# A change to a kernel

A Trainium2 kernel in raw Bass for eight cores. Each change is traced through the code before it is run; then its result is given, and at the end why.

## The inputs

From the reference program:

~~~python
D_MODEL = 1024
BATCH = 4
SEQ = 4096
DEPTH = 1
CTX_LEN = 256
GRID_W = 64
HG_HEADS = 8
HG_HEAD_DIM = 128
HG_WIDTH = HG_HEADS * HG_HEAD_DIM
CONV_WIDTH = 1024
CONV_K = 3
MIX_WIDTH = HG_WIDTH + CONV_WIDTH
HG_COLS = 5 * HG_WIDTH
CONV_COLS = 4 * CONV_WIDTH
IN_COLS = HG_COLS + CONV_COLS
CHUNK = 64
EPS = 1e-6
def setup_inputs(seed: int = 0) -> dict:
    key = jax.random.key(seed)
    ks = jax.random.split(key, 13)
    f32 = jnp.float32
    x = jax.random.normal(ks[0], (BATCH, SEQ, D_MODEL), f32)
    c = jax.random.normal(ks[1], (BATCH, D_MODEL), f32)
    ctx = jax.random.normal(ks[2], (BATCH, CTX_LEN, D_MODEL), f32)
    c_ctx = jax.random.normal(ks[3], (D_MODEL,), f32)
    norm_w = 1.0 + 0.02 * jax.random.normal(ks[4], (DEPTH, D_MODEL), f32)
    w_ada = 0.5 * D_MODEL ** -0.5 * jax.random.normal(ks[5], (DEPTH, D_MODEL, 3 * D_MODEL), f32)
    b_ada = 0.02 * jax.random.normal(ks[6], (DEPTH, 3 * D_MODEL), f32)
    w_in = D_MODEL ** -0.5 * jax.random.normal(ks[7], (DEPTH, D_MODEL, IN_COLS), f32)
    hg_lb_logits = 0.1 * jax.random.normal(ks[8], (2, DEPTH + 1, HG_WIDTH), f32)
    hg_onorm_w = 1.0 + 0.02 * jax.random.normal(ks[9], (DEPTH, HG_HEAD_DIM), f32)
    conv_w = CONV_K ** -0.5 * jax.random.normal(ks[10], (DEPTH, CONV_K, CONV_WIDTH), f32)
    w_out = MIX_WIDTH ** -0.5 * jax.random.normal(ks[11], (DEPTH, MIX_WIDTH, D_MODEL), f32)
    final_norm_w = 1.0 + 0.02 * jax.random.normal(ks[12], (D_MODEL,), f32)
    return {'x': x, 'c': c, 'ctx': ctx, 'c_ctx': c_ctx, 'norm_w': norm_w, 'w_ada': w_ada,
            'b_ada': b_ada, 'w_in': w_in, 'hg_lb_logits': hg_lb_logits, 'hg_onorm_w': hg_onorm_w,
            'conv_w': conv_w, 'w_out': w_out, 'final_norm_w': final_norm_w}
~~~

## The kernel

This version passes the check below. Parts that the changes do not touch are left out, as marked.

~~~python
import numpy as np
from contextlib import ExitStack
import concourse.bass as bass
import concourse.mybir as mybir
from concourse.bass_utils import run_bass_kernel_spmd
F32 = mybir.dt.float32
BF16 = mybir.dt.bfloat16
AF = mybir.ActivationFunctionType
ALU = mybir.AluOpType
EPS = 1e-6
class Cfg:
    def __init__(self, D=1024, NH=8, NCC=8, T_OWN=2048, T_PRE=2048, T_CTX=256, GRID_W=64):
        self.D, self.NH, self.NCC = D, NH, NCC
        self.T_OWN, self.T_PRE, self.T_CTX, self.GRID_W = T_OWN, T_PRE, T_CTX, GRID_W
        self.KD = D // 128
        self.NM = NH + NCC
        self.HALF = min(512, D)
        self.NHALF = D // self.HALF
FULL = Cfg()
def build(cfg):
    D, NH, NCC, KD, NM = cfg.D, cfg.NH, cfg.NCC, cfg.KD, cfg.NM
    T_OWN, T_PRE, T_CTX = cfg.T_OWN, cfg.T_PRE, cfg.T_CTX
    HALF, NHALF = cfg.HALF, cfg.NHALF
    NBO, NBP = T_OWN // 512, T_PRE // 512
    NCO, NCX = T_OWN // 128, T_CTX // 128
    GW = cfg.GRID_W
    nc = bass.Bass("TRN2", target_bir_lowering=False)
    dt = lambda n, s, k="ExternalInput": nc.dram_tensor(n, s, F32, kind=k).ap()
    x_pre, x_own, x_ctx = dt("x_pre", [T_PRE, D]), dt("x_own", [T_OWN, D]), dt("x_ctx", [T_CTX, D])
    cvec_d = dt("cvec", [128, KD * 2])
    wss_d = dt("w_ss", [KD, 128, 2 * D])
# ... lines 32 to 44 left out
    out_d = dt("out", [T_OWN, D], "ExternalOutput")
    pe, act, dve, pool, sp = nc.tensor, nc.scalar, nc.vector, nc.gpsimd, nc.sync
    with ExitStack() as es:
        names = """d_lbl d_misc d_fw d_c d_ss0 d_ss1 d_ss2 d_ss3 d_ga d_gb d_x0 d_x1 d_x2 d_x3 d_x4 d_x5 d_x6 d_x7
            d_pa0 d_pa1 d_pa2 d_pa3 d_pa4 d_pa5 d_pa6 d_pa7 d_zb
            d_wh0 d_wh1 d_wc0 d_wc1 d_wo0 d_wo1 d_wo2 d_wo3 d_xr0 d_xr1 d_xr2 d_out0 d_out1 d_out2
            g_const g_ones v_lb a_lb a_c v_c p_ada a_row v_row p_mT v_mod a_sqx a_ln a_rstd g_xs p_xT a_ev v_ev
            p_z a_sg p_v v_v a_f v_E g_cy v_kh p_kT v_kt p_P v_S v_rep p_ga v_gate
            p_gt p_g p_z0 p_z1 p_q p_h p_v2 p_cg p_one p_bg p_kT2 p_PF p_PG p_AT p_o p_out
            a_sgt a_sgg a_kt a_s0 a_s1 a_ln2 a_q a_hs a_sq a_v a_rF a_rG a_ep a_en a_rl a_rs a_fsq a_fln a_frs
            v_k v_c1 v_c2 v_t2 v_t3 v_sil v_fin v_UF v_UG v_m v_sc2 v_mr v_sF v_sG v_u v_yt v_ot
            g_bb g_q g_yc g_SF g_SG g_y g_acc g_yx""".split()
        S = {n: es.enter_context(nc.semaphore(n)) for n in names}
        sb = lambda st, n, s, d=F32: st.enter_context(nc.sbuf_tensor("s_" + n, s, d))
# ... lines 59 to 74 left out
        pb = [es.enter_context(nc.psum_tensor(f"pb{i}", [128, 512], F32)) for i in range(8)]
        stP = ExitStack()
        NXT = 8
        xt = [sb(stP, f"xt{i}", [128, D]) for i in range(NXT)]
# ... lines 79 to 81 left out
        W = sb(stP, "W", [128, 4 * 2 * D])
        junk = sb(stP, "junk", [128, D], BF16)
# ... lines 84 to 87 left out
        wss = [W[:, i * 2 * D:(i + 1) * 2 * D] for i in range(4)]
# ... lines 89 to 94 left out
        preps = [("pre", 3), ("pre", 2), ("own", 3), ("pre", 1), ("own", 2), ("pre", 0), ("own", 1), ("ctx", 0), ("own", 0)]
        NPREP = len(preps)
        prep_tiles = [NCX if k == "ctx" else 4 for k, b in preps]
        tile0 = [sum(prep_tiles[:p]) for p in range(NPREP)]
        NT = sum(prep_tiles)
        prep_of = [p for p in range(NPREP) for i in range(prep_tiles[p])]
        ssq = sb(stP, "ssq", [128, NT]); rstd = sb(stP, "rstd", [128, NT])
        prep_of_pre = {b: p for p, (k, b) in enumerate(preps) if k == "pre"}
        P_CTX = [p for p, (k, b) in enumerate(preps) if k == "ctx"][0]
        def hT_dest(p, j):
            kind, b = preps[p]
            if kind == "own":
                return hT_own[:, b, j, :]
            return hTc[:, j, :] if kind == "ctx" else hTp[(NBP - 1 - b) % 2][:, j, :]
# ... lines 109 to 111 left out
        NJ = len(jobs)
        NJP = NBP * NH
        def vidx(n):
            return n if n < NJP else NJP + (n - NJP) // 2
        def last_job(i):
            return i if i < NJP else NJP + 2 * (i - NJP) + 1
        def xT_groups(n):
            if n >= NJP:
                return []
            g, i = n // 4, n % 4
            return [(g + 1, 2 * i), (g + 1, 2 * i + 1)]
        def consts_pool(e):
            def step(inst):
                return inst.then_inc(S["g_const"], 1)
            step(e.memset(ident_f[:], 0.0))
            e.wait_ge(S["g_const"], 1)
            step(e.affine_select(out=ident_f[:], in_=ident_f[:], pattern=[[-1, 128]], compare_op=ALU.not_equal,
                                 fill=1.0, base=0, channel_multiplier=1))
            e.wait_ge(S["g_const"], 2)
            step(e.tensor_copy(out=ident_b[:], in_=ident_f[:]))
            step(e.memset(maskA, 1.0))
            step(e.memset(maskB, 1.0))
            step(e.memset(scanmask[:], 1.0))
            step(e.memset(ones_b[:], 1.0))
            e.wait_ge(S["g_const"], 7)
            step(e.affine_select(out=maskA, in_=maskA, pattern=[[1, 128]], compare_op=ALU.is_ge,
                                 fill=0.0, base=0, channel_multiplier=-1))
            step(e.affine_select(out=maskB, in_=maskB, pattern=[[-1, 128]], compare_op=ALU.is_ge,
                                 fill=0.0, base=0, channel_multiplier=1))
            step(e.memset(scanmask[:].rearrange("p (c t) -> p c t", t=65)[:, :, 0:1], 0.0))
        first = [pb[6], pb[7], pb[0], pb[1], pb[3], pb[4], pb[5], pb[6]]
        mrow = W[0:2, 0:2 * D]
        def stageP_sp(e):
            e.dma_start(out=cv[:].rearrange("p a b -> p (a b)"), in_=cvec_d[:, :]).then_inc(S["d_c"], 16)
            def load_ss(c):
                if c >= 4:
                    e.wait_ge(S["p_ada"], c - 3)
                e.dma_start(out=wss[c % 4], in_=wss_d[c, :, :]).then_inc(S[f"d_ss{c % 4}"], 16)
            def load_xt(xi):
                p = prep_of[xi]
                kind, b = preps[p]
                xd = {"pre": x_pre, "own": x_own, "ctx": x_ctx}[kind]
                row = (4 * b + xi - tile0[p]) * 128
                if xi >= NXT:
                    e.wait_ge(S["p_xT"], KD * (prep_of[xi - NXT] + 1))
                e.dma_start(out=xt[xi % NXT][:], in_=xd[row:row + 128, :]).then_inc(S[f"d_x{xi % NXT}"], 16)
            load_ss(0)
            load_ss(1)
            load_ss(2)
            load_ss(3)
            e.dma_start(out=lbl[:].rearrange("p a b c -> p (a b c)"), in_=lbl_d[:, :]).then_inc(S["d_lbl"], 16)
            e.dma_start(out=onw[:], in_=onw_d[:, :]).then_inc(S["d_misc"], 16)
            e.dma_start(out=convw[:].rearrange("p a b -> p (a b)"), in_=convw_d[:, :]).then_inc(S["d_misc"], 16)
            e.dma_start(out=normw[:], in_=normw_d[:, :]).then_inc(S["d_misc"], 16)
            e.dma_start(out=badafm[:], in_=badafm_d[:, :]).then_inc(S["d_misc"], 16)
            for xi in range(4):
                load_xt(xi)
            for c in range(4, KD):
                load_ss(c)
            e.dma_start(out=gate_bc[:], in_=badag_d[:, :]).then_inc(S["d_gb"], 16)
            for xi in range(4, NT):
                load_xt(xi)
        def job_keysT(e, n):
            h, d, hT, N, k, own = jobs[n]
            tb = pb[3][:, :].bitcast(BF16)
            e.wait_ge(S["v_kh"], n + 1)
            if n > 0:
                e.wait_ge(S["v_kt"], n)
            for i in range(N // 128):
                tr = e.transpose(out=tb[:, i * 128:(i + 1) * 128], in_=khat[n % 3][:, i * 128:(i + 1) * 128], identity=ident_b[:])
            tr.then_inc(S["p_kT"], 1)
        def job_outer(e, n):
            h, d, hT, N, k, own = jobs[n]
            e.wait_ge(S["v_kt"], n + 1)
            e.wait_ge(S["v_v"], vidx(n) + 1)
            bank = pb[(4 if d == 0 else 6) + h // 4]
            for i in range(N // 128):
                opens = i == 0 and h % 4 == 0 and (d == 1 or k == 0)
                closes = i == N // 128 - 1 and k == NBP and h % 4 == 3
                mm = e.matmul(bank[:, (h % 4) * 128:(h % 4 + 1) * 128], lhsT=kts[n % 2][:, i, :], rhs=vt[vidx(n) % 3][:, i, :],
                              start=opens, stop=closes)
            mm.then_inc(S["p_P"], 1)
        def stageP_pe(e):
            def xT(p, j, bank):
                G = prep_tiles[p]
                for i in range(G):
                    tr = e.transpose(out=bank[:, i * 128:(i + 1) * 128], in_=xt[(tile0[p] + i) % NXT][:, j * 128:(j + 1) * 128],
                                     identity=ident_f[:])
                tr.then_inc(S["p_xT"], 1)
            def ada(c):
                e.wait_ge(S[f"d_ss{c % 4}"], 16 * (c // 4 + 1))
                for g in range(4):
                    mm = e.matmul(pb[2 + g][0:2, :], lhsT=sc2[:, c, :], rhs=wss[c % 4][:, g * 512:(g + 1) * 512],
                                  start=(c == 0), stop=(c == KD - 1))
                mm.then_inc(S["p_ada"], 1)
            def rows_to_columns():
                for col in range(2 * KD):
                    g = col // 4
                    e.wait_ge(S["a_row" if g % 2 == 0 else "v_row"], g // 2 + 1)
                    tr = e.transpose(out=pb[2][:, 2 * col:2 * col + 2], in_=mrow[:, col * 128:(col + 1) * 128], identity=ident_f[0:2, 0:2])
                tr.then_inc(S["p_mT"], 1)
            e.wait_ge(S["v_c"], 1)
            for c in range(KD - 2):
                ada(c)
            e.wait_ge(S["g_xs"], 4)
            e.wait_ge(S["g_const"], 3)
            for j in range(4):
                xT(0, j, first[j])
            ada(KD - 2)
            ada(KD - 1)
            rows_to_columns()
            for j in range(4, 7):
                xT(0, j, first[j])
            e.wait_ge(S["a_ev"], 1)
            xT(0, 7, first[7])
            for n in range(NJ):
                h, d, hT, N, k, own = jobs[n]
                if k == 0:
                    e.wait_ge(S[f"d_pa{h}"], 16)
                if k < NBP and h == 0:
                    e.wait_ge(S["a_ev"], 4 * (prep_of_pre[NBP - 1 - k] + 1))
                    e.wait_ge(S["v_ev"], 4 * (prep_of_pre[NBP - 1 - k] + 1))
                if n == NJP:
                    e.wait_ge(S["a_ev"], 4 * NPREP)
                    e.wait_ge(S["v_ev"], 4 * NPREP)
                    e.wait_ge(S["d_zb"], 16)
                if n >= 2:
                    e.wait_ge(S["a_sg"], n - 1)
                for j in range(KD):
                    mm = e.matmul(pb[n % 2][:, 0:N], lhsT=wpa[:, h, 0, j, :] if d == 0 else wzb[:, h, j, :], rhs=hT[:, j, 0:N],
                                  start=(j == 0), stop=(j == KD - 1))
                mm.then_inc(S["p_z"], 1)
                if n >= 3:
                    job_outer(e, n - 3)
                for p, j in xT_groups(n):
                    if j == 0:
                        e.wait_ge(S["g_xs"], tile0[p] + prep_tiles[p])
                    if j % 2 == 0:
                        e.wait_ge(S["a_ev"], 4 * p + j // 2)
                    else:
                        e.wait_ge(S["v_ev"], 4 * p + j // 2)
                    xT(p, j, pb[6 + j % 2])
                if own:
# ... lines 255 to 263 left out
        def evict_args(p, j):
            which = 1 if preps[p][0] == "ctx" else 0
            return which, prep_tiles[p] * 128
        def stageP_act(e):
            def squares(p, i):
                xi = tile0[p] + i
                e.wait_ge(S[f"d_x{xi % NXT}"], 16 * (xi // NXT + 1))
                if xi > 0:
                    e.wait_ge(S["a_sqx"], xi)
                e.activation(out=junk[:], in_=xt[xi % NXT][:], func=AF.Square, accum_out=ssq[:, xi:xi + 1]).then_inc(S["a_sqx"], 1)
            def rstds(p):
                c0, c1 = tile0[p], tile0[p] + prep_tiles[p]
                e.wait_ge(S["a_sqx"], c1)
                e.activation(out=rstd[:, c0:c1], in_=ssq[:, c0:c1], func=AF.Ln, scale=1.0 / D, bias=EPS).then_inc(S["a_ln"], 1)
                e.wait_ge(S["a_ln"], p + 1)
                e.activation(out=rstd[:, c0:c1], in_=rstd[:, c0:c1], func=AF.Exp, scale=-0.5).then_inc(S["a_rstd"], 1)
            def evict(p, j, bank):
                which, N = evict_args(p, j)
                e.wait_ge(S["p_xT"], KD * p + j + 1)
                e.activation(out=hT_dest(p, j), in_=bank[:, 0:N], func=AF.Identity,
                             scale=gvec[:, j, which:which + 1], bias=modsb[:, j, which:which + 1]).then_inc(S["a_ev"], 1)
            e.wait_ge(S["d_c"], 16)
            e.activation(out=csg[:], in_=cv[:], func=AF.Sigmoid).then_inc(S["a_c"], 1)
            e.wait_ge(S["v_lb"], 1)
            e.activation(out=oml[:], in_=lbd[:], func=AF.Sigmoid, scale=-1.0).then_inc(S["a_lb"], 1)
            for i in range(4):
                squares(0, i)
            rstds(0)
            for i in range(4):
                squares(1, i)
            rstds(1)
            e.wait_ge(S["p_ada"], KD)
            for g in (0, 2):
                e.activation(out=mrow[:, g * 512:(g + 1) * 512], in_=pb[2 + g][0:2, :], func=AF.Copy).then_inc(S["a_row"], 1)
            e.wait_ge(S["v_mod"], 2)
            for j in range(0, KD, 2):
                evict(0, j, first[j])
            e.wait_ge(S["v_lb"], 2)
            e.wait_ge(S["g_ones"], 5)
            for n in range(NJ):
                h, d, hT, N, k, own = jobs[n]
                e.wait_ge(S["p_z"], n + 1)
                if n >= 2:
                    e.wait_ge(S["v_kh"], n - 1)
                    e.wait_ge(S["v_E"], n - 1)
                    if n - 2 < NJP:
                        e.wait_ge(S["g_cy"], n - 1)
                e.activation(out=sgp[n % 2][:, 0:N], in_=pb[n % 2][:, 0:N], func=AF.Sigmoid, scale=-1.0).then_inc(S["a_sg"], 1)
                e.wait_ge(S["a_sg"], n + 1)
                f0 = 1 if d == 1 else 513 - N
                e.activation(out=fp[n % 2][:, f0:f0 + N], in_=sgp[n % 2][:, 0:N], func=AF.Identity,
                             scale=noml[:, d, h:h + 1], bias=1.0).then_inc(S["a_f"], 1)
                for p, j in xT_groups(n):
                    if j % 2 == 0:
                        evict(p, j, pb[6])
                g, i = n // 4, n % 4
                if g + 2 < NPREP:
                    if i in (1, 2):
                        for x in range(2 * i - 2, min(2 * i, prep_tiles[g + 2])):
                            squares(g + 2, x)
                    if i == 2:
                        rstds(g + 2)
        def stageP_dve(e):
            def evict(p, j, bank):
                which, N = evict_args(p, j)
                e.wait_ge(S["p_xT"], KD * p + j + 1)
                e.tensor_scalar(out=hT_dest(p, j), in0=bank[:, 0:N], scalar1=gvec[:, j, which:which + 1],
                                scalar2=modsb[:, j, which:which + 1], op0=ALU.mult, op1=ALU.add).then_inc(S["v_ev"], 1)
            def keys_copy(n):
                N = jobs[n][3]
                e.wait_ge(S["p_kT"], n + 1)
                if n >= 2:
                    e.wait_ge(S["p_P"], n - 1)
                e.tensor_copy(out=kts[n % 2][:, 0:N // 128, :],
                              in_=pb[3][:, :].bitcast(BF16)[:, 0:N].rearrange("p (a b) -> p a b", b=128)).then_inc(S["v_kt"], 1)
            def keys(n):
                h, d, hT, N, k, own = jobs[n]
                e.wait_ge(S["v_E"], n + 1)
                if n >= 3:
                    e.wait_ge(S["p_kT"], n - 2)
                e.scalar_tensor_tensor(out=khat[n % 3][:, 0:N], in0=sgp[n % 2][:, 0:N], scalar=oml[:, d, h:h + 1],
                                       in1=Ep[n % 2][:, 0:N], op0=ALU.mult, op1=ALU.mult).then_inc(S["v_kh"], 1)
            def scan(n):
                h, d, hT, N, k, own = jobs[n]
                e.wait_ge(S["a_f"], n + 1)
                if d == 0:
                    if 0 < k:
                        e.wait_ge(S["g_cy"], NH * (k - 1) + h + 1)
                    e.tensor_tensor_scan(out=Ep[n % 2][:, 0:N][:, ::-1], data0=fp[n % 2][:, 514 - N:514][:, ::-1], data1=ones512[:, 0:N],
                                         initial=carry[:, h:h + 1] if k > 0 else 1.0, op0=ALU.mult, op1=ALU.mult).then_inc(S["v_E"], 1)
                else:
                    e.tensor_tensor_scan(out=Ep[n % 2][:, 0:N], data0=fp[n % 2][:, 0:N], data1=ones512[:, 0:N], initial=1.0,
                                         op0=ALU.mult, op1=ALU.mult).then_inc(S["v_E"], 1)
            e.wait_ge(S["a_c"], 1)
            e.tensor_tensor(out=sc2[:], in0=cv[:], in1=csg[:], op=ALU.mult).then_inc(S["v_c"], 1)
            e.wait_ge(S["d_lbl"], 16)
            e.tensor_tensor(out=lbd[:], in0=lbl[:, :, 0, :], in1=lbl[:, :, 1, :], op=ALU.subtract).then_inc(S["v_lb"], 1)
            e.wait_ge(S["a_lb"], 1)
            e.tensor_scalar(out=noml[:], in0=oml[:], scalar1=-1.0, scalar2=None, op0=ALU.mult).then_inc(S["v_lb"], 1)
            e.wait_ge(S["p_ada"], KD)
            for g in (1, 3):
                e.tensor_copy(out=mrow[:, g * 512:(g + 1) * 512], in_=pb[2 + g][0:2, :]).then_inc(S["v_row"], 1)
            e.wait_ge(S["d_misc"], 64)
            e.wait_ge(S["p_mT"], 1)
            e.tensor_tensor(out=modsb[:], in0=pb[2][:, 0:4 * KD].rearrange("p (a b) -> p a b", b=2),
                            in1=badafm[:].rearrange("p (a o) -> p a o", o=1).to_broadcast([128, 2 * KD, 2]),
                            op=ALU.add).then_inc(S["v_mod"], 1)
            e.wait_ge(S["v_mod"], 1)
            e.scalar_tensor_tensor(out=gvec[:], in0=modsb[:, KD:2 * KD, :], scalar=1.0,
                                   in1=normw[:].rearrange("p (a o) -> p a o", o=1).to_broadcast([128, KD, 2]),
                                   op0=ALU.add, op1=ALU.mult).then_inc(S["v_mod"], 1)
            e.wait_ge(S["v_mod"], 2)
            for j in range(1, KD, 2):
                evict(0, j, first[j])
            e.wait_ge(S["g_ones"], 5)
            for n in range(NJ):
                h, d, hT, N, k, own = jobs[n]
# ... lines 381 to 389 left out
                if own:
                    i = vidx(n)
                    e.wait_ge(S["p_v"], i + 1)
                    if i >= 3:
                        e.wait_ge(S["p_P"], last_job(i - 3) + 1)
                    e.tensor_copy(out=vt[i % 3][:, 0:N // 128, :], in_=pb[2][:, 0:N].rearrange("p (a b) -> p a b", b=128)).then_inc(S["v_v"], 1)
            keys_copy(NJ - 3)
            scan(NJ - 1)
# ... lines 398 to 401 left out
            for d in range(2):
                for g in range(2):
                    e.tensor_copy(out=Sst[:, 8 * g:8 * g + 8, :].rearrange("p (h d) c -> p d h c", d=2)[:, d],
                                  in_=pb[4 + 2 * d + g][:, :].rearrange("p (h c) -> p h c", c=128)).then_inc(S["v_S"], 1)
        def stageP_pool(e):
            def load_pa(h):
                e.dma_start(out=wpa[:, h].rearrange("p a b c -> p (a b c)"), in_=wpa_d[h, :, :], max_dma_last_dim=4096).then_inc(S[f"d_pa{h}"], 16)
            def scale(p):
                e.wait_ge(S["a_rstd"], p + 1)
                for i in range(prep_tiles[p]):
                    xi = tile0[p] + i
                    e.tensor_scalar(out=xt[xi % NXT][:], in0=xt[xi % NXT][:], scalar1=rstd[:, xi:xi + 1], scalar2=0.0,
                                    op0=ALU.mult, op1=ALU.add).then_inc(S["g_xs"], 1)
            e.wait_ge(S["p_ada"], KD - 3)
            load_pa(0)
            scale(0)
            e.wait_ge(S["p_ada"], KD - 1)
            load_pa(1)
            scale(1)
            e.wait_ge(S["p_ada"], KD)
            load_pa(2)
            load_pa(3)
            e.memset(ones512, 1.0).then_inc(S["g_ones"], 1)
            for i in range(2):
                e.memset(fp[i][:, 0:1], 1.0).then_inc(S["g_ones"], 1)
                e.memset(fp[i][:, 513:514], 1.0).then_inc(S["g_ones"], 1)
            for n in range(NJP):
                h, d, hT, N, k, own = jobs[n]
                e.wait_ge(S["v_E"], n + 1)
                e.tensor_tensor(out=carry[:, h:h + 1], in0=Ep[n % 2][:, 0:1], in1=fp[n % 2][:, 1:2], op=ALU.mult).then_inc(S["g_cy"], 1)
                g, i = n // 4, n % 4
                if n + 4 < NH:
                    load_pa(n + 4)
                if n == 8:
                    e.dma_start(out=W[:, 4 * D:8 * D].bitcast(BF16), in_=wzb_d[:, :], max_dma_last_dim=4096).then_inc(S["d_zb"], 16)
                if i == 2 and g + 2 < NPREP:
                    scale(g + 2)
                if n == 12:
                    e.dma_start(out=wh[0][:], in_=whd_d[0, :, :], max_dma_last_dim=4096).then_inc(S["d_wh0"], 16)
                if n == 16:
# ... lines 442 to 446 left out
        def after_stageP(e):
            e.wait_ge(S["p_P"], NJ)
            e.wait_ge(S["a_ev"], 4 * NPREP)
            e.wait_ge(S["v_ev"], 4 * NPREP)
        stP.close()
        U1 = NH * NBO
# ... lines 453 to 456 left out
        BB = sb(es, "BB", [128, 2, 524])
        EP = sb(es, "EP", [128, 2, 512])
        EN = sb(es, "EN", [128, 2, 512])
# ... lines 460 to 470 left out
        UF = sb(es, "UF", [128, 2, 128]); UG = sb(es, "UG", [128, 3, 128])
# ... lines 472 to 474 left out
        PRJ = pb[0:4]
        KT = pb[4][:, :].bitcast(BF16)
        PP, AT, OO = pb[5], pb[6], pb[7]
        NS = U1 + 5
        NE = U1 + 1
        HB = 261
        def lf_view(k):
            return BB[:, k, 0:2 * HB + 2].rearrange("p (h s) -> p h s", s=HB + 1)[:, :, 0:260].rearrange("p h (c t) -> p h c t", t=65)[:, :, :, 0:64]
        def b_view(k, d):
            return BB[:, k, 1 - d:1 - d + 2 * HB].rearrange("p (h s) -> p h s", s=HB)[:, :, 0:260].rearrange("p h (c t) -> p h c t", t=65)[:, :, :, 0:64]
        def b_col(k, base):
            return BB[:, k, base:base + 260].rearrange("p (c t) -> p c t", t=65)[:, :, 0] if base + 260 <= 524 else \
                BB[:, k, base - 64:base + 196].rearrange("p (c t) -> p c t", t=65)[:, :, 64]
        def by_half(ap):
            return ap.rearrange("p (c h t) -> p h c t", h=2, t=64)
        def blk1(n):
            return n % 4 if (n // 4) % 2 else 3 - n % 4
        def blk2(t):
            return 3 - t % 4 if (t // 4) % 2 else t % 4
        def dF(hd):
            return 0 if hd % 2 else 1
        def unit_of(t):
            return 4 * (t // 4) + 3 - t % 4
        def order(d, b):
            return [4 * b + k for k in (range(4) if d == 0 else range(3, -1, -1))]
        ring, ring_at = [], {}
        for s in range(NS):
            n, m, t = s, s - 1, s - 4
            kinds = []
            if s < NE:
                P1, CV = n < U1, 0 <= m < U1
                kinds = [("gt", m)] * CV + [("g", n)] * P1 + [("z0", n)] * P1 + [("z1", n)] * P1 + [("q", n)] * P1 + \
                    [("h", m)] * CV + [("v", n)] * P1 + [("cg", m)] * CV + [("one", t)] * (t >= 0) + [("bg", m)] * CV
            else:
                for x in range(8):
                    kinds.append(("out", 8 * (s - NE) + x))
# ... lines 511 to 517 left out
        def bank_of(kind, i):
            return PRJ[ring_at[(kind, i)] % 4]
        def take_bank(e, kind, i):
            r = ring_at[(kind, i)]
            if r >= 4:
                was, idx = ring[r - 4]
                e.wait_ge(S[freed_by[was]], idx + 1)
            return PRJ[r % 4]
# ... lines 526 to 536 left out
        MORD = list(range(NH - 1)) + list(range(NH, NM)) + [NH - 1]
        wga = [ymixT[:, (4 + j) if j < 4 else (8 + j), :].bitcast(F32) for j in range(KD)]
        screp = ymixT[:, 11, :].bitcast(F32).rearrange("p (j c) -> p j c", j=KD)
        def stageC_pe(e):
            def gate_ada(j):
                for hf in range(NHALF):
                    mm = e.matmul((AT if hf == 0 else OO)[:, :], lhsT=screp[:, j, :], rhs=wga[j][:, hf * HALF:(hf + 1) * HALF],
                                  start=(j == 0), stop=(j == KD - 1))
                mm.then_inc(S["p_ga"], 1)
            def proj(kind, i, w, b):
                bank = take_bank(e, kind, i)
                for j in range(KD):
                    mm = e.matmul(bank[:, :], lhsT=w[:, j, :], rhs=hT_own[:, b, j, :], start=(j == 0), stop=(j == KD - 1))
                mm.then_inc(S["p_" + kind], 1)
# ... lines 551 to 564 left out
            def outer_G(n, t):
                e.wait_ge(S["a_kt"], t + 4)
                e.wait_ge(S["v_UF"], min(4 * n, 4 * U1))
                for x in range(4):
                    mm = e.matmul(PP[:, x * 128:(x + 1) * 128], lhsT=kt[:, x, :], rhs=vh[:, 4 * blk2(t) + x, :], start=True, stop=True)
                mm.then_inc(S["p_PG"], 1)
            def outer_F(n, t):
                e.wait_ge(S["a_kt"], n + 1)
                e.wait_ge(S["a_v"], n + 1)
                if t >= 0:
                    e.wait_ge(S["v_UG"], 4 * t + 4)
                if n > 0:
                    e.wait_ge(S["v_UF"], 4 * n)
                for x in range(4):
                    mm = e.matmul(PP[:, x * 128:(x + 1) * 128], lhsT=kt[:, 4 + x, :], rhs=vh[:, 4 * blk1(n) + x, :], start=True, stop=True)
                mm.then_inc(S["p_PF"], 1)
            def scores(t, p):
                e.wait_ge(S["v_k"], 2 * unit_of(t) + 2)
                e.wait_ge(S["g_q"], 2 * unit_of(t) + 2)
                if 2 * t + p > 0:
                    e.wait_ge(S["v_m"], 2 * t + p)
                for x in range(2):
                    c = 4 * blk2(t) + 2 * p + x
                    for d in range(2):
                        mm = e.matmul(AT[:, (2 * x + d) * 128:(2 * x + d + 1) * 128], lhsT=kh[:, d, c * 128:(c + 1) * 128],
                                      rhs=qh[:, d, c * 128:(c + 1) * 128], start=True, stop=True)
                mm.then_inc(S["p_AT"], 1)
            def heads_out(t):
                hd, dG = t // 4, 1 - dF(t // 4)
                e.wait_ge(S["v_m"], 2 * t + 2)
                e.wait_ge(S["g_SF"], 4 * (unit_of(t) + 1))
                if t > 0:
                    e.wait_ge(S["v_fin"], t)
                for k, c in enumerate(order(dG, blk2(t))):
                    x = c % 4
                    o = OO[:, x * 128:(x + 1) * 128]
                    cs = slice(c * 128, (c + 1) * 128)
                    e.matmul(o, lhsT=vh[:, c, :], rhs=am[:, x // 2, x % 2, 0, :], start=True, stop=False)
                    e.matmul(o, lhsT=vh[:, c, :], rhs=am[:, x // 2, x % 2, 1, :], start=False, stop=False)
                    e.matmul(o, lhsT=SpF[:, c, :], rhs=qh[:, 1 - dG, cs], start=False, stop=False)
                    e.wait_ge(S["g_SG"], 4 * t + k + 1)
                    mm = e.matmul(o, lhsT=SpG[:, k, :], rhs=qh[:, dG, cs], start=False, stop=True)
                mm.then_inc(S["p_o"], 1)
            def sumsq(t):
                bank = take_bank(e, "one", t)
                e.wait_ge(S["a_sq"], t + 1)
                e.matmul(bank[:, :], lhsT=ones_b[:], rhs=sq, start=True, stop=True).then_inc(S["p_one"], 1)
# ... lines 612 to 624 left out
            for s in range(NE):
# ... lines 626 to 670 left out
                    heads_out(t)
                if CV:
                    proj("cg", m, wv[:, 2], bm)
                if t >= 0:
                    sumsq(t)
                if CV:
                    proj("bg", m, wv[:, 1], bm)
                if 1 <= s <= 3:
                    if s == 1:
                        e.wait_ge(S["d_ga"], 16 * KD)
                        e.wait_ge(S["v_rep"], 1)
                        e.wait_ge(S["v_S"], 4)
# ... lines 683 to 712 left out
        def stageC_act(e):
            after_stageP(e)
            def keys_copy(s, n, t):
                e.wait_ge(S["p_kT2"], s)
                if n > 0 and s > 1:
                    e.wait_ge(S["p_PF"], min(n, U1))
                if t > 0:
                    e.wait_ge(S["p_PG"], t)
                lo, hi = (0 if t >= 0 else 4), (8 if n < U1 else 4)
                e.activation(out=kt[:, lo:hi, :], in_=KT[:, lo * 128:hi * 128].rearrange("p (a b) -> p a b", b=128), func=AF.Copy).then_inc(S["a_kt"], 1)
            def squares(t):
                e.wait_ge(S["p_o"], t + 1)
                if t > 0:
                    e.wait_ge(S["p_one"], t)
                e.wait_ge(S["g_yc"], min(t + 3, U1))
                e.activation(out=sq, in_=OO[:, :], func=AF.Square).then_inc(S["a_sq"], 1)
            def rstd_heads(t):
                e.wait_ge(S["p_one"], t + 1)
                if t > 0:
                    e.wait_ge(S["g_y"], t)
                e.activation(out=rs[:], in_=bank_of("one", t)[:, :], func=AF.Ln, scale=1.0 / 128, bias=EPS).then_inc(S["a_rl"], 1)
                e.wait_ge(S["a_rl"], t + 1)
                e.activation(out=rs[:], in_=rs[:], func=AF.Exp, scale=-0.5).then_inc(S["a_rs"], 1)
# ... lines 736 to 807 left out
            def rstd_rows(p):
                i, k = tiles[p], p % 3
                e.wait_ge(S["g_yx"], p + 1)
                if p == 0:
                    e.wait_ge(S["p_bg"], U1)
                e.activation(out=junk3, in_=yt[k], func=AF.Square, accum_out=fs[:, 0, p:p + 1]).then_inc(S["a_fsq"], 1)
                e.wait_ge(S["a_fsq"], p + 1)
                e.activation(out=fs[:, 1, p:p + 1], in_=fs[:, 0, p:p + 1], func=AF.Ln, scale=1.0 / D, bias=EPS).then_inc(S["a_fln"], 1)
                e.wait_ge(S["a_fln"], p + 1)
                e.activation(out=fs[:, 2, p:p + 1], in_=fs[:, 1, p:p + 1], func=AF.Exp, scale=-0.5).then_inc(S["a_frs"], 1)
# ... lines 818 to 865 left out
            def mask_scores(t, p):
                e.wait_ge(S["p_AT"], 2 * t + p + 1)
                if t > 0:
                    e.wait_ge(S["p_o"], t)
                e.tensor_tensor(out=am[:, p].rearrange("p x d c -> p x (d c)"), in0=AT[:, :].rearrange("p (x y) -> p x y", x=2),
                                in1=mask2[:].rearrange("p (o a) b -> p o (a b)", o=1).to_broadcast([128, 2, 256]),
                                op=ALU.mult).then_inc(S["v_m"], 1)
            def finish(t):
                e.wait_ge(S["a_rs"], t + 1)
                e.scalar_tensor_tensor(out=rs[:], in0=OO[:, :], scalar=onw[:, 0:1], in1=rs[:], op0=ALU.mult, op1=ALU.mult).then_inc(S["v_fin"], 1)
            def keys(n):
                hd = n // 4
                if n >= 4:
                    e.wait_ge(S["p_AT"], 2 * (n - 4) + 2)
                    e.wait_ge(S["p_kT2"], n)
                for k in range(2):
                    d = dF(hd) if k == 0 else 1 - dF(hd)
                    e.wait_ge(S["a_en"], 2 * n + k + 1)
                    e.scalar_tensor_tensor(out=kh[:, d, blk1(n) * 512:(blk1(n) + 1) * 512], in0=sg[:, k, :],
                                           scalar=oml[:, d, hd:hd + 1], in1=EP[:, k, :] if d == 1 else EN[:, k, :],
                                           op0=ALU.mult, op1=ALU.mult).then_inc(S["v_k"], 1)
# ... lines 887 to 890 left out
                e.tensor_tensor(out=cgt[m % 2][:], in0=bank_of("bg", m)[:, :], in1=cgt[m % 2][:], op=ALU.mult).then_inc(S["v_t3"], 1)
# ... lines 892 to 953 left out
                    e.tensor_tensor(out=u[:], in0=bank_of("cg", m)[:, :], in1=u[:], op=ALU.mult).then_inc(S["v_u"], 1)
                if P1:
                    keys(n)
            def gated(p, hf):
                q = 2 * p + hf
                e.wait_ge(S["p_out"], q + 1)
                if hf == 0 and p >= 3:
                    e.wait_ge(S["v_ot"], p - 2)
                e.tensor_tensor(out=yt[p % 3][:, hf * HALF:(hf + 1) * HALF], in0=bank_of("out", q)[:, 0:HALF],
                                in1=gate_bc[:, hf * HALF:(hf + 1) * HALF], op=ALU.mult).then_inc(S["v_yt"], 1)
            def scaled(p):
                if p == 0:
                    e.wait_ge(S["d_fw"], 16)
                if p < 3:
                    e.wait_ge(S["p_bg"], U1)
                e.wait_ge(S["a_frs"], p + 1)
                if p >= 3:
                    e.wait_ge(S[f"d_out{p % 3}"], 16 * (p // 3))
                e.scalar_tensor_tensor(out=ot[p % 3], in0=yt[p % 3], scalar=fs[:, 2, p:p + 1], in1=fw_bc,
                                       op0=ALU.mult, op1=ALU.mult).then_inc(S["v_ot"], 1)
# ... lines 974 to 1005 left out
            def load_wh(hd):
                e.dma_start(out=wh[hd % 2][:], in_=whd_d[hd, :, :], max_dma_last_dim=4096).then_inc(S[f"d_wh{hd % 2}"], 16)
            def load_wc(cc):
                e.dma_start(out=wc[cc % 2][:], in_=wcv_d[cc, :, :], max_dma_last_dim=4096).then_inc(S[f"d_wc{cc % 2}"], 16)
            def load_wo(g):
                e.dma_start(out=wog[g], in_=wout_d[:, 4 * g * D:4 * (g + 1) * D], max_dma_last_dim=4096).then_inc(S[f"d_wo{g}"], 16)
# ... lines 1012 to 1038 left out
            def gate_out(t):
                hd, tk = t // 4, slice(blk2(t) * 512, (blk2(t) + 1) * 512)
                e.wait_ge(S["v_fin"], t + 1)
                e.tensor_tensor(out=ymixT[:, hd, tk], in0=rs[:], in1=ymixT[:, hd, tk], op=ALU.mult).then_inc(S["g_y"], 1)
            def conv_out(m):
                tk = slice(blk1(m) * 512, (blk1(m) + 1) * 512)
                e.wait_ge(S["v_t3"], m + 1)
                e.wait_ge(S["v_c2"], m + 1)
                e.tensor_tensor(out=ymixT[:, NH + m // 4, tk], in0=acc[:], in1=cgt[m % 2][:], op=ALU.mult).then_inc(S["g_yc"], 1)
            def queries(n):
                hd, b = n // 4, blk1(n)
                e.wait_ge(S["v_k"], 2 * n + 2)
                e.wait_ge(S["a_q"], n + 1)
                if n >= 4:
                    e.wait_ge(S["p_o"], n - 3)
                for k in range(2):
                    d = dF(hd) if k == 0 else 1 - dF(hd)
                    e.tensor_tensor(out=qh[:, d, b * 512:(b + 1) * 512], in0=qf[:],
                                    in1=EP[:, k, :] if d == 0 else EN[:, k, :], op=ALU.mult).then_inc(S["g_q"], 1)
# ... lines 1058 to 1092 left out
            def residual(p):
                e.wait_ge(S["v_yt"], 2 * p + 2)
                e.wait_ge(S[f"d_xr{p % 3}"], 16 * (p // 3 + 1))
                e.tensor_tensor(out=yt[p % 3], in0=yt[p % 3], in1=xr[p % 3], op=ALU.add).then_inc(S["g_yx"], 1)
# ... lines 1097 to 1117 left out
            def load_x(p):
                i = tiles[p]
                if p >= 3:
                    e.wait_ge(S["g_yx"], p - 2)
                elif p < 2:
                    e.wait_ge(S["p_bg"], U1 - 4)
                else:
                    e.wait_ge(S["g_q"], 2 * U1)
                e.dma_start(out=xr[p % 3], in_=x_own[i * 128:(i + 1) * 128, :]).then_inc(S[f"d_xr{p % 3}"], 16)
# ... lines 1127 to 1142 left out
def host_prep(cfg, inp, b, s, HGW, CW):
    D, NH, NCC, KD, NM = cfg.D, cfg.NH, cfg.NCC, cfg.KD, cfg.NM
# ... lines 1145 to 1178 left out
    def grp(off):
        return w[:, off:off + 128].reshape(KD, 128, 128).transpose(1, 0, 2)
# ... lines 1181 to 1200 left out
def assemble(cfg, results, B, SEQ):
    out = np.empty((B, SEQ, cfg.D), np.float32)
    for b in range(B):
        for s in range(2):
            r = results[b * 2 + s]["out"]
            if s == 0:
                out[b, :cfg.T_OWN] = r[::-1]
            else:
                out[b, cfg.T_PRE:] = r
    return out
_NC_CACHE = {}
def kernel(**inputs):
    cfg = FULL
    inp = {k: np.asarray(v) for k, v in inputs.items()}
    B, SEQ, _ = inp["x"].shape
    assert B * 2 == 8 and SEQ == cfg.T_OWN + cfg.T_PRE
    if "nc" not in _NC_CACHE:
        _NC_CACHE["nc"] = build(cfg)
    nc = _NC_CACHE["nc"]
    in_maps = [host_prep(cfg, inp, b, s, 1024, 1024) for b in range(B) for s in range(2)]
    res = run_bass_kernel_spmd(nc, in_maps, core_ids=list(range(8)))
    return assemble(cfg, res.results, B, SEQ)
~~~

## The check

Each version is built for the chip and then run in the instruction-level simulator with its race detector on. The run must end, and the outputs must be finite and agree with the reference within bounds. A version can fail by a data race, a semaphore race, a deadlock, NaN or inf, wrong values, a read of memory that it has not written, or a refusal by the build. The simulator fills memory that was never written with NaN and refuses most reads of bytes that still belong to an earlier tile.

## Change 1, to the kernel above

~~~diff
--- before.py
+++ after.py
@@ -45,10 +45,10 @@
     out_d = dt("out", [T_OWN, D], "ExternalOutput")
     pe, act, dve, pool, sp = nc.tensor, nc.scalar, nc.vector, nc.gpsimd, nc.sync
     with ExitStack() as es:
-        names = """d_lbl d_misc d_fw d_c d_ss0 d_ss1 d_ss2 d_ss3 d_ga d_gb d_x0 d_x1 d_x2 d_x3 d_x4 d_x5 d_x6 d_x7
+        names = """d_lbl d_misc d_fw d_c d_ss0 d_ss1 d_ss2 d_ss3 d_ga d_gb d_x0 d_x1 d_x2 d_x3 d_x4 d_x5 d_x6 d_x7 d_x8 d_x9 d_x10 d_x11 d_sa0 d_sa1 d_sa2 d_sa3
             d_pa0 d_pa1 d_pa2 d_pa3 d_pa4 d_pa5 d_pa6 d_pa7 d_zb
             d_wh0 d_wh1 d_wc0 d_wc1 d_wo0 d_wo1 d_wo2 d_wo3 d_xr0 d_xr1 d_xr2 d_out0 d_out1 d_out2
-            g_const g_ones v_lb a_lb a_c v_c p_ada a_row v_row p_mT v_mod a_sqx a_ln a_rstd g_xs p_xT a_ev v_ev
+            g_const g_ones v_lb a_lb a_c v_c p_ada v_row p_mT v_mod a_sqx a_ln a_rstd g_xs p_xT a_ev v_ev
             p_z a_sg p_v v_v a_f v_E g_cy v_kh p_kT v_kt p_P v_S v_rep p_ga v_gate
             p_gt p_g p_z0 p_z1 p_q p_h p_v2 p_cg p_one p_bg p_kT2 p_PF p_PG p_AT p_o p_out
             a_sgt a_sgg a_kt a_s0 a_s1 a_ln2 a_q a_hs a_sq a_v a_rF a_rG a_ep a_en a_rl a_rs a_fsq a_fln a_frs
@@ -98,6 +98,20 @@
         tile0 = [sum(prep_tiles[:p]) for p in range(NPREP)]
         NT = sum(prep_tiles)
         prep_of = [p for p in range(NPREP) for i in range(prep_tiles[p])]
+        homes = [xt[i][:] for i in range(NXT)] + [W[:, (4 + i) * D:(5 + i) * D] for i in range(4)]
+        set_of = {0: [0, 1, 2, 3], 1: [4, 5, 6, 7], 2: [8, 9, 10, 11], 3: [0, 1, 2, 3], 4: [4, 5, 6, 7], 5: [8, 9, 10, 11],
+                  6: [0, 1, 2, 3], 7: [4, 5], 8: [6, 7, 0, 1]}
+        home = [set_of[p][i] for p in range(NPREP) for i in range(prep_tiles[p])]
+        PREP_W = 5
+        nth_at = [home[:xi + 1].count(home[xi]) for xi in range(NT)]
+        last_at = [max([prep_of[y] for y in range(xi) if home[y] == home[xi]], default=-1) for xi in range(NT)]
+        xT_at = {p: 2 + 4 * (p - 1) if p < 8 else 28 for p in range(1, NPREP)}
+        sq_at = {}
+        for p in range(1, NPREP):
+            sq_at[p] = [xT_at[p] - 3 + i // 2 for i in range(prep_tiles[p])]
+        sq_at[7] = [xT_at[7] - 3] * 2
+        sq_at[8] = [25, 25, 27, 27]
+        rstd_at = {p: max(sq_at[p]) for p in sq_at}
         ssq = sb(stP, "ssq", [128, NT]); rstd = sb(stP, "rstd", [128, NT])
         prep_of_pre = {b: p for p, (k, b) in enumerate(preps) if k == "pre"}
         P_CTX = [p for p, (k, b) in enumerate(preps) if k == "ctx"][0]
@@ -116,10 +130,11 @@
         def last_job(i):
             return i if i < NJP else NJP + 2 * (i - NJP) + 1
         def xT_groups(n):
-            if n >= NJP:
-                return []
-            g, i = n // 4, n % 4
-            return [(g + 1, 2 * i), (g + 1, 2 * i + 1)]
+            out = []
+            for p in range(1, NPREP):
+                per = 4 if preps[p][0] == "ctx" else 2
+                out += [(p, j) for j in range(KD) if xT_at[p] + j // per == n]
+            return out
         def consts_pool(e):
             def step(inst):
                 return inst.then_inc(S["g_const"], 1)
@@ -146,26 +161,34 @@
             def load_ss(c):
                 if c >= 4:
                     e.wait_ge(S["p_ada"], c - 3)
-                e.dma_start(out=wss[c % 4], in_=wss_d[c, :, :]).then_inc(S[f"d_ss{c % 4}"], 16)
+                if c == 0:
+                    for g in range(4):
+                        e.dma_start(out=wss[0][:, g * 512:(g + 1) * 512], in_=wss_d[0, :, g * 512:(g + 1) * 512]).then_inc(S[f"d_sa{g}"], 16)
+                else:
+                    e.dma_start(out=wss[c % 4], in_=wss_d[c, :, :]).then_inc(S[f"d_ss{c % 4}"], 16)
             def load_xt(xi):
                 p = prep_of[xi]
                 kind, b = preps[p]
                 xd = {"pre": x_pre, "own": x_own, "ctx": x_ctx}[kind]
                 row = (4 * b + xi - tile0[p]) * 128
-                if xi >= NXT:
-                    e.wait_ge(S["p_xT"], KD * (prep_of[xi - NXT] + 1))
-                e.dma_start(out=xt[xi % NXT][:], in_=xd[row:row + 128, :]).then_inc(S[f"d_x{xi % NXT}"], 16)
+                if last_at[xi] >= 0:
+                    e.wait_ge(S["p_xT"], KD * (last_at[xi] + 1))
+                elif home[xi] >= NXT:
+                    e.wait_ge(S["p_ada"], KD)
+                e.dma_start(out=homes[home[xi]], in_=xd[row:row + 128, :]).then_inc(S[f"d_x{home[xi]}"], 16)
             load_ss(0)
             load_ss(1)
             load_ss(2)
+            load_xt(0)
             load_ss(3)
             e.dma_start(out=lbl[:].rearrange("p a b c -> p (a b c)"), in_=lbl_d[:, :]).then_inc(S["d_lbl"], 16)
             e.dma_start(out=onw[:], in_=onw_d[:, :]).then_inc(S["d_misc"], 16)
             e.dma_start(out=convw[:].rearrange("p a b -> p (a b)"), in_=convw_d[:, :]).then_inc(S["d_misc"], 16)
             e.dma_start(out=normw[:], in_=normw_d[:, :]).then_inc(S["d_misc"], 16)
             e.dma_start(out=badafm[:], in_=badafm_d[:, :]).then_inc(S["d_misc"], 16)
-            for xi in range(4):
-                load_xt(xi)
+            load_xt(1)
+            load_xt(2)
+            load_xt(3)
             for c in range(4, KD):
                 load_ss(c)
             e.dma_start(out=gate_bc[:], in_=badag_d[:, :]).then_inc(S["d_gb"], 16)
@@ -195,30 +218,31 @@
             def xT(p, j, bank):
                 G = prep_tiles[p]
                 for i in range(G):
-                    tr = e.transpose(out=bank[:, i * 128:(i + 1) * 128], in_=xt[(tile0[p] + i) % NXT][:, j * 128:(j + 1) * 128],
+                    tr = e.transpose(out=bank[:, i * 128:(i + 1) * 128], in_=homes[home[tile0[p] + i]][:, j * 128:(j + 1) * 128],
                                      identity=ident_f[:])
                 tr.then_inc(S["p_xT"], 1)
             def ada(c):
-                e.wait_ge(S[f"d_ss{c % 4}"], 16 * (c // 4 + 1))
+                if c > 0:
+                    e.wait_ge(S[f"d_ss{c % 4}"], 16 * (c // 4 + (c % 4 > 0)))
                 for g in range(4):
+                    if c == 0:
+                        e.wait_ge(S[f"d_sa{g}"], 16)
                     mm = e.matmul(pb[2 + g][0:2, :], lhsT=sc2[:, c, :], rhs=wss[c % 4][:, g * 512:(g + 1) * 512],
                                   start=(c == 0), stop=(c == KD - 1))
                 mm.then_inc(S["p_ada"], 1)
             def rows_to_columns():
                 for col in range(2 * KD):
-                    g = col // 4
-                    e.wait_ge(S["a_row" if g % 2 == 0 else "v_row"], g // 2 + 1)
+                    if col % 4 == 0:
+                        e.wait_ge(S["v_row"], col // 4 + 1)
                     tr = e.transpose(out=pb[2][:, 2 * col:2 * col + 2], in_=mrow[:, col * 128:(col + 1) * 128], identity=ident_f[0:2, 0:2])
                 tr.then_inc(S["p_mT"], 1)
             e.wait_ge(S["v_c"], 1)
-            for c in range(KD - 2):
+            for c in range(KD):
                 ada(c)
             e.wait_ge(S["g_xs"], 4)
             e.wait_ge(S["g_const"], 3)
             for j in range(4):
                 xT(0, j, first[j])
-            ada(KD - 2)
-            ada(KD - 1)
             rows_to_columns()
             for j in range(4, 7):
                 xT(0, j, first[j])
@@ -228,7 +252,7 @@
                 h, d, hT, N, k, own = jobs[n]
                 if k == 0:
                     e.wait_ge(S[f"d_pa{h}"], 16)
-                if k < NBP and h == 0:
+                if k < NBP and h == 0 and n > 0:
                     e.wait_ge(S["a_ev"], 4 * (prep_of_pre[NBP - 1 - k] + 1))
                     e.wait_ge(S["v_ev"], 4 * (prep_of_pre[NBP - 1 - k] + 1))
                 if n == NJP:
@@ -238,6 +262,8 @@
                 if n >= 2:
                     e.wait_ge(S["a_sg"], n - 1)
                 for j in range(KD):
+                    if n == 0:
+                        e.wait_ge(S["a_ev" if j % 2 == 0 else "v_ev"], j // 2 + 1)
                     mm = e.matmul(pb[n % 2][:, 0:N], lhsT=wpa[:, h, 0, j, :] if d == 0 else wzb[:, h, j, :], rhs=hT[:, j, 0:N],
                                   start=(j == 0), stop=(j == KD - 1))
                 mm.then_inc(S["p_z"], 1)
@@ -267,10 +293,10 @@
         def stageP_act(e):
             def squares(p, i):
                 xi = tile0[p] + i
-                e.wait_ge(S[f"d_x{xi % NXT}"], 16 * (xi // NXT + 1))
+                e.wait_ge(S[f"d_x{home[xi]}"], 16 * nth_at[xi])
                 if xi > 0:
                     e.wait_ge(S["a_sqx"], xi)
-                e.activation(out=junk[:], in_=xt[xi % NXT][:], func=AF.Square, accum_out=ssq[:, xi:xi + 1]).then_inc(S["a_sqx"], 1)
+                e.activation(out=junk[:], in_=homes[home[xi]], func=AF.Square, accum_out=ssq[:, xi:xi + 1]).then_inc(S["a_sqx"], 1)
             def rstds(p):
                 c0, c1 = tile0[p], tile0[p] + prep_tiles[p]
                 e.wait_ge(S["a_sqx"], c1)
@@ -289,15 +315,11 @@
             for i in range(4):
                 squares(0, i)
             rstds(0)
-            for i in range(4):
-                squares(1, i)
-            rstds(1)
-            e.wait_ge(S["p_ada"], KD)
-            for g in (0, 2):
-                e.activation(out=mrow[:, g * 512:(g + 1) * 512], in_=pb[2 + g][0:2, :], func=AF.Copy).then_inc(S["a_row"], 1)
             e.wait_ge(S["v_mod"], 2)
             for j in range(0, KD, 2):
                 evict(0, j, first[j])
+            for i in range(2):
+                squares(1, i)
             e.wait_ge(S["v_lb"], 2)
             e.wait_ge(S["g_ones"], 5)
             for n in range(NJ):
@@ -316,13 +338,12 @@
                 for p, j in xT_groups(n):
                     if j % 2 == 0:
                         evict(p, j, pb[6])
-                g, i = n // 4, n % 4
-                if g + 2 < NPREP:
-                    if i in (1, 2):
-                        for x in range(2 * i - 2, min(2 * i, prep_tiles[g + 2])):
-                            squares(g + 2, x)
-                    if i == 2:
-                        rstds(g + 2)
+                for p in range(1, NPREP):
+                    for x in range(prep_tiles[p]):
+                        if sq_at[p][x] == n:
+                            squares(p, x)
+                    if rstd_at[p] == n:
+                        rstds(p)
         def stageP_dve(e):
             def evict(p, j, bank):
                 which, N = evict_args(p, j)
@@ -361,7 +382,7 @@
             e.wait_ge(S["a_lb"], 1)
             e.tensor_scalar(out=noml[:], in0=oml[:], scalar1=-1.0, scalar2=None, op0=ALU.mult).then_inc(S["v_lb"], 1)
             e.wait_ge(S["p_ada"], KD)
-            for g in (1, 3):
+            for g in range(4):
                 e.tensor_copy(out=mrow[:, g * 512:(g + 1) * 512], in_=pb[2 + g][0:2, :]).then_inc(S["v_row"], 1)
             e.wait_ge(S["d_misc"], 64)
             e.wait_ge(S["p_mT"], 1)
@@ -410,17 +431,14 @@
                 e.wait_ge(S["a_rstd"], p + 1)
                 for i in range(prep_tiles[p]):
                     xi = tile0[p] + i
-                    e.tensor_scalar(out=xt[xi % NXT][:], in0=xt[xi % NXT][:], scalar1=rstd[:, xi:xi + 1], scalar2=0.0,
+                    e.tensor_scalar(out=homes[home[xi]], in0=homes[home[xi]], scalar1=rstd[:, xi:xi + 1], scalar2=0.0,
                                     op0=ALU.mult, op1=ALU.add).then_inc(S["g_xs"], 1)
-            e.wait_ge(S["p_ada"], KD - 3)
+            e.wait_ge(S["p_ada"], KD - 4)
             load_pa(0)
             scale(0)
-            e.wait_ge(S["p_ada"], KD - 1)
+            e.wait_ge(S["p_ada"], KD)
             load_pa(1)
-            scale(1)
-            e.wait_ge(S["p_ada"], KD)
             load_pa(2)
-            load_pa(3)
             e.memset(ones512, 1.0).then_inc(S["g_ones"], 1)
             for i in range(2):
                 e.memset(fp[i][:, 0:1], 1.0).then_inc(S["g_ones"], 1)
@@ -429,13 +447,14 @@
                 h, d, hT, N, k, own = jobs[n]
                 e.wait_ge(S["v_E"], n + 1)
                 e.tensor_tensor(out=carry[:, h:h + 1], in0=Ep[n % 2][:, 0:1], in1=fp[n % 2][:, 1:2], op=ALU.mult).then_inc(S["g_cy"], 1)
-                g, i = n // 4, n % 4
-                if n + 4 < NH:
-                    load_pa(n + 4)
-                if n == 8:
+                if n + 3 < NH:
+                    load_pa(n + 3)
+                if n == xT_at[PREP_W] + 5:
+                    e.wait_ge(S["p_xT"], KD * (PREP_W + 1))
                     e.dma_start(out=W[:, 4 * D:8 * D].bitcast(BF16), in_=wzb_d[:, :], max_dma_last_dim=4096).then_inc(S["d_zb"], 16)
-                if i == 2 and g + 2 < NPREP:
-                    scale(g + 2)
+                for p in range(1, NPREP):
+                    if rstd_at[p] == n:
+                        scale(p)
                 if n == 12:
                     e.dma_start(out=wh[0][:], in_=whd_d[0, :, :], max_dma_last_dim=4096).then_inc(S["d_wh0"], 16)
                 if n == 16:
@@ -504,7 +523,7 @@
             if s < NE:
                 P1, CV = n < U1, 0 <= m < U1
                 kinds = [("gt", m)] * CV + [("g", n)] * P1 + [("z0", n)] * P1 + [("z1", n)] * P1 + [("q", n)] * P1 + \
-                    [("h", m)] * CV + [("v", n)] * P1 + [("cg", m)] * CV + [("one", t)] * (t >= 0) + [("bg", m)] * CV
+                    [("h", m)] * CV + [("v", n)] * P1 + [("cg", m)] * CV + [("bg", m)] * CV + [("one", t)] * (t >= 0)
             else:
                 for x in range(8):
                     kinds.append(("out", 8 * (s - NE) + x))
@@ -671,10 +690,10 @@
                     heads_out(t)
                 if CV:
                     proj("cg", m, wv[:, 2], bm)
+                if CV:
+                    proj("bg", m, wv[:, 1], bm)
                 if t >= 0:
                     sumsq(t)
-                if CV:
-                    proj("bg", m, wv[:, 1], bm)
                 if 1 <= s <= 3:
                     if s == 1:
                         e.wait_ge(S["d_ga"], 16 * KD)
~~~

### Trace

**Step 1. Hunks in order.**
- Names: adds `d_x8`..`d_x11` and `d_sa0`..`d_sa3`, drops `a_row`.
- Tables: `homes`, `set_of`, `home`, `nth_at`, `last_at`, `xT_at`, `sq_at`, `rstd_at`. Homes 8..11 are W columns 4D..8D.
- `xT_groups`: driven by `xT_at`.
- `load_ss(0)`: split in four on `d_sa*`.
- `load_xt`: new homes and waits. Issue order changed.
- PE: `xT` reads `homes`, `ada` waits changed, all `ada` calls precede the transposes, `rows_to_columns` waits on `v_row` only.
- PE job 0: the block wait on `a_ev`/`v_ev` is removed for n = 0 and replaced by a wait per j.
- ACT: squares and rstds rescheduled, `a_row` copies removed.
- DVE: copies all four `mrow` pieces.
- Pool: scale, `load_pa` and `wzb` timing.
- Stage C: `one` and `bg` swapped in the ring and on PE.

**Step 2. Tables by hand.** The prep sizes are 4,4,4,4,4,4,4,2,4, so `tile0` is 0,4,8,12,16,20,24,28,30 and NT = 34. `xT_at` is 2,6,10,14,18,22,26,28 for p = 1..8. p = 7 uses 4 per job (26, 27) and p = 8 takes 28..31, below NJP = 32. Groups stay ascending in (p, j), so the `p_xT` counts `KD * p + j + 1` hold.

**Step 3. Homes 8..11 overlay wss[2] and wss[3].** Can tile 8 land while `ada(6)` or `ada(7)` still reads? `last_at[8]` is -1 and home 8 >= NXT, so `e.wait_ge(S["p_ada"], KD)` runs first. The increment rides on the last matmul of c = 7, and TensorE matmuls complete in program order, as the Trainium skill's TensorE page states. Tile 20 (p = 5, home 8) waits for `p_xT` 24, the end of p = 2. The wzb load at n = 23 waits for `p_xT` 48, the end of p = 5. These are closed.

**Step 4. Counts of the split load.** c = 0 waits `d_sa{g}` 16 before each matmul. c = 4 waits `d_ss0` for 16*(1+0) = 16, its first increment. c = 5 waits `d_ss1` for 32. Each matches the DMAs issued. `load_ss(4)` waits `p_ada` 1, so WAR on wss[0] is kept.

**Step 5. Load counts of xt.** Home 0 is used by p = 0, 3, 6, 8, and `nth_at` gives 1, 2, 3, 4. Tile 32 waits for `p_xT` 56, reached at PE job 25; ACT squares it at n = 27. There is no circular wait among the printed lines.

**Step 6. Squares order.** Tiles 4, 5 come before the loop; tiles 6, 7 and `rstds(1)` come at n = 0. p = 2 has n = 3, 3, 4, 4 and p = 8 has 25, 25, 27, 27. The order is ascending, so `a_sqx >= xi` is met. For p = 8 Pool scales at n = 27 after `v_E` 28, and PE needs `g_xs` 34 at n = 28. Whether DVE places `scan(27)` before its n = 28 evict is in left-out lines of stageP_dve, so this stays undecided.

**Step 7. rows_to_columns.** DVE copies pb[2]..pb[5] into mrow and gives `v_row` 1..4. PE waits 1 before columns 0..3, and 4 before columns 12..15. Writing pb[2] columns 0..31 needs its g = 0 copy done: `v_row` 1 covers that. pb[3], pb[4], pb[5] are reused by `first[4..6]` only after `v_row` 4. mrow is W[0:2, 0:2D], which is clear of homes 8..11.

**Step 8. Job 0 and the banks of prep 0.** `first = [pb[6], pb[7], pb[0], pb[1], pb[3], pb[4], pb[5], pb[6]]` is unchanged. So `xT(0, 2, first[2])` leaves its four transposes in pb[0], 512 columns, and ACT reads them in its second evict, which brings `a_ev` from 1 to 2.

Job n = 0 writes `pb[n % 2][:, 0:N]`, that is pb[0][:, 0:512], with `start=(j == 0)`. Which wait orders that write after the evict of j = 2? Formerly n = 0 passed `k < NBP and h == 0` and waited `a_ev` 4 and `v_ev` 4. Now the condition carries `and n > 0`, so n = 0 skips it.

What remains before the first matmul is `e.wait_ge(S["a_ev"], 1)` ahead of `xT(0, 7, first[7])`, then `d_pa0`, then the per-j wait with j = 0: `a_ev >= 0//2 + 1 = 1`. Value 1 says only that `hT` column block 0 was evicted from pb[6]. It says nothing about pb[0].

The matmul of j = 0 therefore may start while ACT reads pb[0] for j = 2, or before that read begins. j = 1 waits `v_ev` 1, and only j = 2 waits `a_ev` 2, after two matmuls have already written the bank.

**Step 9. Could another chain order it?** The `d_pa0` load waits `p_ada` KD-4 on Pool and has no tie to ACT evicts. `xT(0, 7)` waits only `a_ev` 1. `g_xs`, `v_row` and `p_mT` all precede evict j = 0. The left-out PE lines come after the matmuls of the job. Nothing closes it.

The Trainium skill's PSUM page says TensorE write and ScalarE read on one bank and quadrant at once is a collision, and that the hardware does not arbitrate. With `start` the transposed x would also be overwritten, so `hT` block 2 could be wrong.

**Step 10. The sibling bank.** pb[1] holds j = 3, evicted by DVE as `v_ev` 2. Job 1 writes pb[1] after job 0 has waited `v_ev` 4 at j = 7, so that one is ordered. pb[6] at job 2 (`xT(1, 0)`) follows the same `v_ev` 4, covering `first[7]`.

**Step 11. Remaining places.** `load_pa(n + 3)` for n = 0..4 covers heads 3..7; 0, 1, 2 are loaded before. `hTp[0]` is rewritten by p = 3 from n = 10, after jobs 0..7. For stage C, the ring and PE order both place `bg` before `one`; the consumers are partly left out, so their order against the swap is not decided here.

**Step 12. Forecast.** The fault of step 8 stands on every schedule as an unordered pair: the PE write of pb[0] at n = 0, j = 0 against ACT's evict of j = 2 from pb[0]. It comes early, before any effect of stage C. The undecided points in steps 6 and 11 rest on unseen lines and rank below it. Wrong values could be the consequence if the race were not reported. The expected result is a reported data race on PSUM bank 0.

Verdict before the run: it fails with a data race (chance of passing: 4 in 100).

### Result

The version failed with a data race.

~~~text
PsumBankConflict: PSUM bank conflict (core 0): PE WRITE(pb0) and the earlier Activation READ(pb0) both use PSUM bank 0, partitions 0-31, and nothing orders them: the earlier instruction is Activation instruction #10 and engine PE is only synchronized with Activation instructions through #9.
Prior Instruction I-10115 : ACT Activation out=[dt.bfloat16@s_hTp0_set+1024:[[4096, 128], [1, 512]]] in=[dt.float32@pb0_set:[[512, 128], [1, 512]], dt.float32@s_modsb_set+4:[[32, 128], [1, 1]], dt.float32@s_gvec_set+4:[[16, 128], [1, 1]], 0] func=ActivationFunctionType.Identity  update:S[a_ev]++1
Current Instruction I-1598 :  PE Matmult out=[dt.float32@pb0_set:[[512, 128], [1, 512]]] in=[dt.bfloat16@s_hTp0_set:[[4096, 128], [1, 512]], dt.bfloat16@s_wpa_set:[[16384, 128], [1, 128]]] start_tensor_calc=True stop_tensor_calc=False tile_size=(128, 128) tile_position=(0, 0) 
~~~

## Trying a fix

Step 8 found this fault. The message's `pb0` is bank `first[2]`; Activation #10 is the evict of j = 2, which raises `a_ev` to 2. PE's job 0 matmul follows ACT only through #9, the evict of j = 0, because its j = 0 wait asks for `a_ev` 1.

~~~diff
--- before.py
+++ after.py
@@ -264,5 +264,5 @@
                 for j in range(KD):
                     if n == 0:
-                        e.wait_ge(S["a_ev" if j % 2 == 0 else "v_ev"], j // 2 + 1)
+                        e.wait_ge(S["a_ev" if j % 2 == 0 else "v_ev"], j // 2 + 1 + (j == 0))
                     mm = e.matmul(pb[n % 2][:, 0:N], lhsT=wpa[:, h, 0, j, :] if d == 0 else wzb[:, h, j, :], rhs=hT[:, j, 0:N],
                                   start=(j == 0), stop=(j == KD - 1))
~~~

The j = 0 matmul now waits for `a_ev` 2, so the read of pb[0] is over before its first write; the other per-j waits stay. That evict needs only `p_xT` 3 and `v_mod` 2, both raised without job 0, so no cycle arises. `pb[1]` is already covered by `v_ev` 4. What remains is the order of `scan(27)` in the left-out DVE lines and the consumers of the swapped ring, either of which could hide a second fault. Chance of passing: 82 in 100.

The patched version passed the check.

The run confirms that the wait for `a_ev` 2 at j = 0 closes the fault and that no second fault shows in the simulator; the patched version was not run on a chip. The patch cures the fault: it orders the first write of pb[0] after its last read. The overlap that it takes away, of the matmuls of j = 0 and j = 1 with the evict of j = 2, is the fault itself, since those matmuls write the bank that the evict reads.

## Why change 1 failed

The rule that decides the case is the PSUM page's and the check's: two engines on one bank and quadrant need an order. Before the change, job 0's full wait for `a_ev` 4 and `v_ev` 4 protected its output bank as well as its operand.

A result on the chip could be wrong (not run): colliding reads mostly return wrong data, and a late read finds the first partial sums of z instead of x.

The trace in hindsight. The forecast of a data race on PSUM bank 0 was right. Step 8 decided it, and step 9's search for another ordering chain is settled by the message. Step 6 (`scan(27)` on DVE) and step 11 (the consumers of `one` and `bg`) were left undecided because of left-out lines. The patched version keeps both places unchanged and passes in the simulator, so neither fails there.

To carry over. When one full wait ahead of a matmul group is split into a wait per operand block, check the output bank as well: the group's first write must be ordered, by its first wait or an earlier one, after every evict that reads that bank.
